# A change to a kernel

A Trainium2 kernel in Tile. Each change is traced through the code before it is run; then its result is given, and at the end why.

## The inputs

From the reference program:

~~~python
D_MODEL = 1024
BATCH = 1
SEQ = 256
DEPTH = 2
MIX_WIDTH = D_MODEL
SGU_CHUNK = 128
SGU_WIDTH = MIX_WIDTH // 2
SGU_GROUPS = 4
SGU_GROUP_DIM = SGU_WIDTH // SGU_GROUPS
ATT_WIDTH = MIX_WIDTH - SGU_WIDTH
ATT_HEAD_DIM = 64
ATT_HEADS = ATT_WIDTH // ATT_HEAD_DIM
IDX_HEADS = 4
IDX_HEAD_DIM = 64
TOPK_MAX = 256
ROPE_THETA = 500000.0
ROPE_FRACTION = 4
D_FF = 2816
Q_BLOCK = 128
RMS_EPS = 1e-6
N_MOD = 9
OFF_SGU_U = 0
OFF_SGU_V = OFF_SGU_U + SGU_WIDTH
OFF_Q = OFF_SGU_V + SGU_WIDTH
OFF_K = OFF_Q + ATT_WIDTH
OFF_V = OFF_K + ATT_WIDTH
OFF_IQ = OFF_V + ATT_WIDTH
OFF_IK = OFF_IQ + IDX_HEADS * IDX_HEAD_DIM
OFF_IW = OFF_IK + IDX_HEAD_DIM
PROJ_WIDTH = OFF_IW + IDX_HEADS
GRID_W = 64
CTX_LEN = 256
N_MIXERS = 2
N_ATTN_LAYERS = (DEPTH + N_MIXERS - 1) // N_MIXERS
N_LRU_LAYERS = DEPTH // N_MIXERS
HEAD_DIM = 64
N_HEADS = D_MODEL // HEAD_DIM
N_KV_HEADS = 4
GQA_GROUP = N_HEADS // N_KV_HEADS
WINDOW = 128
BLOCK = 128
ROPE_BASE = 10000.0
D_RNN = 1280
CONV_W = 4
def setup_inputs(seed=0):
    out = dict(first_inputs(seed))
    for name, value in second_inputs(seed + 1).items():
        if name != "x":
            out[name + "_2"] = value
    return out
def setup_inputs(seed=0):
    import zlib
    import numpy as np
    out = dict(_drawn_inputs(seed))
    spreads = {}
    factors = {'ada_b': 3.473,
     'norm_ffn1': 8.0,
     'norm_mix': 5.043,
     'sgu_b': 8.0,
     'norm_ffn2': 8.0,
     'final_norm': 8.068,
     'attn_sink_2': 64.0,
     'lru_conv_b_2': 18.49,
     'lru_b_a_2': 200.0,
     'lru_b_i_2': 200.0,
     'ada_b_2': 6.196,
     'norm_g_2': 3.566,
     'lru_w_a_2': 6.678,
     'lru_w_i_2': 3.135}
    for name, (base, spread) in spreads.items():
        noise = np.random.default_rng([zlib.crc32(name.encode()), seed]).standard_normal(out[name].shape)
        drawn = base * np.exp(spread * noise) if base else spread * noise
        out[name] = __import__('jax').numpy.asarray(drawn.astype(out[name].dtype))
    for name, factor in factors.items():
        out[name] = (out[name] * factor).astype(out[name].dtype)
    return out
~~~

## The kernel

This version passes the check below. Parts that the changes do not touch are left out, as marked.

~~~python
from contextlib import ExitStack
import numpy as np
import concourse.bass as bass
import concourse.tile as tile
from concourse import mybir
from concourse._compat import with_exitstack
F = mybir.dt.float32
FR = mybir.dt.float32r
I32 = mybir.dt.int32
AF = mybir.ActivationFunctionType
OP = mybir.AluOpType
AX = mybir.AxisListType
D = 1024
S = 256
# ... lines 15 to 52 left out
        self.fn, self.chunks, self.pe, self.needs, self.gives, self.glue = fn, chunks, pe, needs, gives, glue
class Chunk:
    def __init__(self, parts, dims, use=None, pre=None, plain=False):
        self.parts, self.dims, self.use, self.pre, self.plain = parts, dims, use, pre, plain
# ... lines 57 to 66 left out
class Builder:
    LS, LT, RAW, HI = 4, 6, 5, 5
    CG = 2
# ... lines 70 to 87 left out
    def g(self, dt=F):
        return self.p_g.tile([128, 1024], dt, name=self.name("g"), tag="g")
    def h(self, dt=F):
        return self.p_h.tile([128, 512], dt, name=self.name("h"), tag="h")
    def sm(self):
        return self.p_sm.tile([128, 32], F, name=self.name("s"), tag="s")
    def ps(self):
        return self.p_ps.tile([128, 512], F, name=self.name("ps"), tag="ps")
    def st(self, out, fn, chunks=(), pe=0.0, needs=(), gives=(), glue=False):
        out.append(Step(fn, list(chunks), pe, list(needs), list(gives), glue))
# ... lines 98 to 116 left out
        nc.scalar.copy(out=hi[:, :n], in_=ch.raw[:, :n])
# ... lines 118 to 200 left out
        self.nc.scalar.copy(out=hi, in_=src)
# ... lines 202 to 213 left out
    def setup(self):
# ... lines 215 to 218 left out
        for j, nm in enumerate(("c", "c_2", "c_ctx_2")):
            src = t[nm] if nm == "c_ctx_2" else t[nm][0]
            nc.scalar.dma_start(out=cc[8 * j:8 * j + 8, :128], in_=src.rearrange("(k p) -> k p", p=128))
        self.ident = cst[:, C_ID:C_ID + 128]
# ... lines 223 to 227 left out
        one = self.h()
# ... lines 229 to 246 left out
    def setup_vecs(self, i, parts):
        nc = self.nc
        rows = self.h()
# ... lines 250 to 259 left out
        nc.scalar.copy(out=self.vcol[i], in_=p[:, :n])
# ... lines 261 to 268 left out
        for tt in range(2):
            self.nc.sync.dma_start(out=self.xr[:, tt], in_=self.t["x"][0, tt * 128:(tt + 1) * 128, :])
    def setup_rope(self):
# ... lines 272 to 288 left out
        for out, quarter in ((self.rsin, 0.0), (self.rcos, 0.25)):
# ... lines 290 to 295 left out
            src = an[:, :16]
            for cpart in (c1, c2, c3):
                nc.vector.scalar_tensor_tensor(out=rr, in0=kk, scalar=-cpart, in1=src, op0=OP.mult, op1=OP.add)
                src = rr
# ... lines 300 to 304 left out
    def setup_ctx(self):
        nc, t = self.nc, self.t
        nc.gpsimd.dma_start(out=self.cr, in_=t["ctx_2"][0].rearrange("(t p) d -> p t d", p=128))
        self.sink = self.const(16, "sink")
        sk = t["attn_sink_2"]
        nc.gpsimd.dma_start(out=self.sink, in_=bass.AP(tensor=sk.tensor, offset=sk.offset, ap=[[0, 128], [1, 16]]))
    def setup_lru(self):
        nc, t = self.nc, self.t
        rows = self.h()
# ... lines 314 to 322 left out
        self.rows = rows
    def setup_lru2(self):
        nc, rows = self.nc, self.rows
        self.rows = None
# ... lines 327 to 354 left out
    def ada_sums(self, w, j, c0, st, bias=None):
# ... lines 356 to 382 left out
        nc, st = self.nc, {}
# ... lines 384 to 401 left out
        self.st(out, sums, pe=0.45, needs=[], gives=[((id(dst), 0), 1.5)])
        self.st(out, fin, pe=0.45, needs=[(id(dst), 0)], gives=[((id(dst), 1), 1.0)])
        return out
    def ada_row(self, w, b, j, c0, kind, dst, gain=None):
        nc, st = self.nc, {}
# ... lines 407 to 412 left out
        self.st(out, parts, gives=[((id(dst), 0), 3.0)])
# ... lines 414 to 427 left out
        self.st(out, fin, pe=0.9, needs=[(id(dst), 0)], gives=[((id(dst), 1), 1.5)])
        return out
    def ada_both(self, w, j, kind, b, g, dsts):
        nc, out, st = self.nc, [], {}
# ... lines 432 to 458 left out
        self.st(out, fin, pe=0.9, needs=[(id(dsts), 0)], gives=[((id(d), 1), 1.0) for d in dsts])
# ... lines 460 to 472 left out
        self.st(out, fn, pe=1.8, needs=[(id(src), 1)], gives=[((id(dst), 1), 1.5)])
# ... lines 474 to 485 left out
    def norm(self, x, A, SH, hT, e, vec_events=False):
        nc = self.nc
        chains, trs = [], []
        for tt in range(2):
# ... lines 490 to 496 left out
            def tr(tt=tt, st=st):
# ... lines 498 to 500 left out
                ts = slice(tt * 128, (tt + 1) * 128)
                for half in range(2):
                    p = self.blocks_T(h[:, half * 512:(half + 1) * 512], 4).rearrange("p (k t) -> p k t", k=4)
                    v = self.h().rearrange("p (k t) -> p k t", k=4)
                    for k in range(4):
                        a, b = [z[0][:, 4 * half + k:4 * half + k + 1] for z in (A, SH)]
                        if k < 2:
                            nc.vector.tensor_scalar(out=v[:, k], in0=p[:, k], scalar1=a, scalar2=b,
                                                    op0=OP.mult, op1=OP.add)
                        else:
                            nc.scalar.activation(out=v[:, k], in_=p[:, k], func=AF.Identity, scale=a, bias=b)
                    self.put_split(hT[half][:, :, ts], hT[2 + half][:, :, ts], v)
# ... lines 513 to 516 left out
    def in_pair(self, out, w, c0, hT, done, needs=(), gives=()):
        st = {}
        for h in range(2):
            ch = Chunk([(None, w[h * 512:(h + 1) * 512, c0:c0 + 256].rearrange("(k p) c -> p k c", p=128))], (4, 256))
            def fn(h=h, ch=ch):
                if h == 0:
                    st["p"] = self.ps().rearrange("p (m t) -> p m t", m=2)
                mm, p = self.nc.tensor.matmul, st["p"]
                xh, xl = hT[h], hT[2 + h]
                for m in range(2):
                    cs = slice(m * 128, (m + 1) * 128)
# ... lines 528 to 539 left out
    def tok_chunks(self, out, w, r0, nk, c0, n, src, done, needs=(), gives=()):
        st = {}
        for q in range(nk // 2):
            rows = slice(r0 + q * 256, r0 + (q + 1) * 256)
            ch = Chunk([(None, w[rows, c0:c0 + n].rearrange("(k p) c -> p k c", p=128))], (2, n))
            def fn(q=q, ch=ch):
                if q == 0:
                    st["p"] = [self.ps(), self.ps()]
                mm = self.nc.tensor.matmul
                for kk in range(2):
                    k = q * 2 + kk
                    xh, xl = src(k)
                    for tt in range(2):
                        ts = slice(tt * 128, (tt + 1) * 128)
# ... lines 554 to 561 left out
    def out_mm(self, acc, ch, ah, al, tt, first, last):
        mm = self.nc.tensor.matmul
        ts = slice(tt * 128, (tt + 1) * 128)
        for c in range(2):
            cs = slice(c * 512, (c + 1) * 512)
# ... lines 567 to 569 left out
        for c in range(2):
            cs = slice(c * 512, (c + 1) * 512)
            mm(acc[2 * tt + c], al[:, ts], ch.hi[:, cs], start=False, stop=last)
    def out_steps(self, w, order, act, e, finish, gives, tail=4):
        per, acc = [], []
        nk = len(order)
        chs = {k: Chunk([(None, w[k * 128:(k + 1) * 128, :])], (D,)) for k in order}
        def use(k, tts):
            if k == order[0] and 0 in tts:
                acc[:] = [self.ps() for _ in range(4)]
            for tt in tts:
                self.out_mm(acc, chs[k], act[k][0], act[k][1], tt, k == order[0], k == order[-1])
                if k == order[-1]:
# ... lines 583 to 585 left out
        for k in order[:nk - tail]:
            out = []
            self.st(out, lambda k=k: use(k, (0, 1)), [chs[k]], 2.65, needs=[(e, "a", k)])
            per.append(out)
        last = []
        for tt in range(2):
            for k in order[nk - tail:]:
                self.st(last, lambda tt=tt, k=k: use(k, (tt,)), [chs[k]] if tt == 0 else [], 1.32,
                        needs=[(e, "a", k)], gives=[gives(tt)] if k == order[-1] else (), glue=tt + k > order[nk - tail])
        return per, last
    def add_gated(self, x, y, tt, G):
        nc = self.nc
        for c in range(2):
            cs = slice(c * 512, (c + 1) * 512)
            u = self.h()
            nc.vector.tensor_tensor(out=u, in0=y[c], in1=G[0][:, cs], op=OP.mult)
            nc.vector.tensor_tensor(out=x[:, tt, cs], in0=x[:, tt, cs], in1=u, op=OP.add)
    def add_normed(self, x, y, tt, G):
# ... lines 604 to 608 left out
        nc.vector.tensor_tensor(out=ss[:, 2:3], in0=ss[:, 0:1], in1=ss[:, 1:2], op=OP.add)
        r = self.rstd(ss[:, 2:3])
        for c in range(2):
            cs = slice(c * 512, (c + 1) * 512)
            u = self.h()
            nc.vector.scalar_tensor_tensor(out=u, in0=y[c], scalar=r, in1=G[0][:, cs], op0=OP.mult, op1=OP.mult)
            nc.vector.tensor_tensor(out=x[:, tt, cs], in0=x[:, tt, cs], in1=u, op=OP.add)
# ... lines 616 to 618 left out
    def put_act(self, act, k, src):
        ah, al = self.act_tile()
        self.put_split(ah, al, src)
# ... lines 622 to 625 left out
        out, st = [], {}
# ... lines 627 to 636 left out
    def sqrelu_pair(self, w1, hT, act, e, i, needs):
        nc = self.nc
        out = []
        def got(p):
            r = self.h().rearrange("p (m t) -> p m t", m=2)
            nc.scalar.activation(out=r, in_=p, func=AF.Relu)
# ... lines 643 to 646 left out
    def mlp(self, pair, w_in, w_out, hT, e, finish, gives):
        n = w_out.shape[0] // 256
        act = [None] * (2 * n)
        per, last = self.out_steps(w_out, list(range(2 * n)), act, e, finish, gives)
        out = []
        for i in range(n):
# ... lines 653 to 655 left out
            if i >= 2:
                for k in (2 * i - 4, 2 * i - 3):
                    if k < 2 * n - 4:
                        out += per[k]
        return out + last
    def ctx_out(self, out, w, r0, nk, act, y, first, needs, gives):
        nc = self.nc
        def done(c):
            def fn(p):
                cs = slice(c * 512, (c + 1) * 512)
                if first and c == 0:
                    y[:] = [self.g(), self.g()]
                for tt in range(2):
                    if first:
                        nc.scalar.copy(out=y[tt][:, cs], in_=p[tt])
                    else:
                        nc.vector.tensor_tensor(out=y[tt][:, cs], in0=y[tt][:, cs], in1=p[tt], op=OP.add)
# ... lines 673 to 678 left out
    def ctx_mlp(self, w1, w2, hT, y, e):
        out = []
        n, per = DFF2 // 256, self.CG
        for g in range(n // per):
            act = [None] * (2 * per)
            for i in range(per):
                out += self.sqrelu_pair(w1[:, g * per * 256:(g + 1) * per * 256], hT, act, (e, g), i,
                                        [(e, "T", 0), (e, "T", 1)] if g + i == 0 else ())
            if g == n // per - 1:
                self.st(out, hT.clear)
            self.ctx_out(out, w2, g * per * 256, 2 * per, act, y, g == 0, [((e, g), "a", 2 * per - 1)], [((e, "y"), 1.5)])
        return out
    def rope16(self, t, n, tt):
# ... lines 692 to 703 left out
        tt_(out=x2, in0=d, in1=e, op=OP.add)
    def blocks_T(self, src, n):
        p = self.ps()
        for j in range(n):
            self.nc.tensor.transpose(p[:, j * 128:(j + 1) * 128], src[:, j * 128:(j + 1) * 128], self.ident)
        return p
    def mix(self, l, hT, e, finish, gives):
        nc, t = self.nc, self.t
        w = t["mix_w_in"][l]
        out, st = [], {}
        Q0, K0, V0, I0 = 1024, 1536, 2048, 2560
        tsl = [slice(0, 128), slice(128, 256)]
        def prep_sgu():
            raw = self.h().rearrange("p (g s) -> p g s", g=4)
            nc.gpsimd.dma_start(out=raw, in_=t["sgu_w"][l].rearrange("g t s -> t g s"))
            bs = self.h()
            b = t["sgu_b"][l]
            nc.gpsimd.dma_start(out=bs, in_=bass.AP(tensor=b.tensor, offset=b.offset, ap=[[0, 128], [1, 512]]))
            st["sw"], st["bs"] = raw, bs.rearrange("p (g s) -> p g s", g=4)
        def sgu_T():
            p = self.blocks_T(st["sw"].rearrange("p g s -> p (g s)"), 4)
# ... lines 725 to 742 stand in the diff
                i = self.h().rearrange("p (n k) -> p n k", k=64)
                nc.scalar.copy(out=i[:, :5], in_=p[tt][:, :320].rearrange("p (n k) -> p n k", k=64))
                wi = self.sm()
                nc.scalar.copy(out=wi[:, :4], in_=p[tt][:, 320:324])
                self.rope16(i, 5, tt)
                nc.vector.tensor_copy(out=i[:, 5], in_=i[:, 4])
                st["i"].append(i)
                st["wi"].append(wi)
        def got_qk(key):
            def got(p):
                st[key + "t"] = []
                for tt in range(2):
                    q = self.h().rearrange("p (n k) -> p n k", k=64)
                    nc.scalar.copy(out=q, in_=p[tt].rearrange("p (n k) -> p n k", k=64))
                    self.rope16(q, 8, tt)
                    st[key + "t"].append(q)
            return got
        def got_v(p):
            st["v"] = self.g().rearrange("p (t c) -> p t c", t=2)
            for tt in range(2):
                nc.scalar.copy(out=st["v"][:, tt], in_=p[tt])
        def got_va(p):
            st["va"] = self.g().rearrange("p (t c) -> p t c", t=2)
            for tt in range(2):
# ... lines 767 to 778 stand in the diff
            sc = self.h()
# ... lines 780 to 786 stand in the diff
                    wi = st["wi"][tt][:, 2 * m + a:2 * m + a + 1]
                    if m + a == 0:
                        nc.vector.tensor_scalar(out=sc[:, :n], in0=r[:, a, :n], scalar1=wi, scalar2=None, op0=OP.mult)
                    else:
                        nc.vector.scalar_tensor_tensor(out=sc[:, :n], in0=r[:, a, :n], scalar=wi, in1=sc[:, :n],
                                                       op0=OP.mult, op1=OP.add)
            dg = sc[:, n - 128:n]
            nc.vector.tensor_tensor(out=dg, in0=dg, in1=self.low, op=OP.add)
            st[f"sc{tt}"] = sc
        def topk(tt):
            n = 128 * (tt + 1)
            sc = st[f"sc{tt}"]
            for r in range(8):
                m8 = self.sm()
                nc.vector.max(out=m8[:, :8], in_=sc[:, :n])
                nc.vector.match_replace(out=sc[:, :n], in_to_replace=m8[:, :8], in_values=sc[:, :n], imm_value=-BIG)
# ... lines 803 to 821 stand in the diff
            sc = st[f"sc{tt}"]
            P = [self.g().rearrange("p (h k) -> p h k", k=n) for _ in range(tt + 1)]
            hp = 1024 // n
            mx = self.sm()
            for b in range(8 // per):
# ... lines 827 to 835 stand in the diff
            for i, pt in enumerate(P):
                nc.vector.tensor_reduce(out=mx[:, i * hp:(i + 1) * hp], in_=pt, axis=AX.X, op=OP.max)
            nc.vector.tensor_scalar(out=mx[:, 8:16], in0=mx[:, :8], scalar1=-1.0, scalar2=None, op0=OP.mult)
            for h in range(8):
                pt = P[h // hp][:, h % hp]
                nc.scalar.activation(out=pt, in_=pt, func=AF.Exp, bias=mx[:, 8 + h:9 + h], accum_out=mx[:, 16 + h:17 + h])
            nc.vector.reciprocal(out=mx[:, 24:32], in_=mx[:, 16:24])
            for h in range(8):
                pt = P[h // hp][:, h % hp]
                nc.vector.tensor_scalar(out=pt, in0=pt, scalar1=mx[:, 24 + h:25 + h], scalar2=None, op0=OP.mult)
            st[f"P{tt}"] = P
            st[f"sc{tt}"] = None
        def p_T(m):
            st[f"pt{m}"] = []
            for a in range(2):
                h = 2 * m + a
                p = self.ps()
                P0, P1 = st["P0"][0], st["P1"][h // 4]
                nc.tensor.transpose(p[:, 0:128], P0[:, h], self.ident)
# ... lines 855 to 864 stand in the diff
            for j in range(3):
                for a in range(2):
                    rows = slice(a * 64, a * 64 + 64)
                    h = 2 * m + a
                    pt = st[f"pt{m}"][a]
                    v = st["v"][:, j // 2, h * 64:(h + 1) * 64]
                    os = slice(128, 256) if j else slice(0, 128)
                    nc.tensor.matmul(o[rows, os], v, pt[:, j * 128:(j + 1) * 128], start=j < 2, stop=j != 1,
                                     skip_group_check=True)
            st[f"pt{m}"] = None
            if m % 2 == 0:
                st["at"] = self.act_tile()
            ah, al = st["at"]
# ... lines 878 to 885 left out
        def sgu(i):
            ah, al = self.act_tile()
            mp = self.ps().rearrange("p (j c t) -> p j c t", j=2, c=2)
# ... lines 889 to 894 left out
            zz = z.rearrange("p (j c t) -> p j c t", j=2, c=2)
            for j in range(2):
                nc.vector.tensor_tensor(out=zz[:, j], in0=mp[:, j],
                                        in1=st["bs"][:, 2 * i + j, None, :].to_broadcast([128, 2, 128]), op=OP.add)
            z = z.rearrange("p (m t) -> p m t", m=2)
            nc.vector.tensor_tensor(out=z, in0=z, in1=st[f"u{i}"], op=OP.mult)
            st[f"u{i}"] = None
            self.put_act(act, 2 * i, z)
        act = [None] * 8
        ht = self.of_h(hT)
        hn = [(e, "T", 0), (e, "T", 1)]
# ... lines 906 to 921 stand in the diff
        self.st(out, lambda: scores(1), pe=3.5, needs=[E("k1"), E("qT")], gives=[(E("P1"), 10.0)])
        self.in_pair(out, w, 0, hT, got_u(0), gives=[(E("u0"), 0.8)])
        self.st(out, lambda: scores(0), pe=1.8, needs=[E("k0")], gives=[(E("P0"), 8.0)])
        self.in_pair(out, w, 256, hT, got_u(1), gives=[(E("u1"), 0.8)])
        self.st(out, hT.clear)
        self.st(out, sgu_T, pe=0.5, needs=[E("sw")], gives=[(E("swT"), 1.0)])
        self.st(out, lambda: sgu(0), pe=1.0, needs=[E("u0"), E("swT")], gives=[(E("a", j), 3.0) for j in range(2)])
        self.st(out, lambda: sgu(1), pe=1.0, needs=[E("u1")], gives=[(E("a", 2 + j), 3.0) for j in range(2)])
        for m in range(5):
            if m < 4:
                self.st(out, lambda m=m: p_T(m), pe=0.7, needs=[E("P1"), E("P0")], gives=[(E("pt", m), 1.0)])
            if m:
                self.st(out, lambda m=m - 1: pv(m), pe=0.7, needs=[E("pt", m - 1)], gives=[(E("a", 3 + m), 1.3)])
        self.st(out, st.clear)
        per, last = self.out_steps(t["mix_w_out"][l], list(range(8)), act, e, finish, gives)
        for s in per:
            out += s
        return out + last
    def rope64(self, tab, dst, src, n, tt):
# ... lines 941 to 943 left out
        w = self.h()[:, :n * 64].rearrange("p (n a b k) -> p n a b k", n=n, a=2, b=2)
        s5 = src.rearrange("p n (a b k) -> p n a b k", a=2, b=2)
        for b in range(2):
            for a in range(2):
                nc.vector.tensor_tensor(out=w[:, :, a, b], in0=s5[:, :, a, 1 - b],
                                        in1=s[:, None, a, b].to_broadcast([128, n, 16]), op=OP.mult)
        nc.vector.tensor_tensor(out=dst, in0=src, in1=c, op=OP.mult)
        nc.vector.tensor_tensor(out=dst, in0=dst, in1=w.rearrange("p n a b k -> p n (a b k)"), op=OP.add)
    def attn(self, hT, is_x, kv, e, finish, gives, y=None):
        nc, t = self.nc, self.t
        w = t["attn_w_qkv_2"][0]
# ... lines 955 to 966 stand in the diff
                nc.scalar.copy(out=v[:, tt], in_=p[tt][:, 256:512])
                kd = self.h().rearrange("p (n r k) -> p n r k", n=4, r=2)
                src = p[tt][:, :256].rearrange("p (n k) -> p n k", k=64)
                if is_x:
                    self.rope64(st["rope"], kd[:, :, 0], src, 4, tt)
                else:
                    nc.scalar.copy(out=kd[:, :, 0], in_=src)
                nc.vector.tensor_copy(out=kd[:, :, 1], in_=kd[:, :, 0])
                st["kd"].append(kd)
            kv.append((ks, v))
        def k_T():
# ... lines 978 to 986 stand in the diff
                st[f"qt{c}"] = []
                for tt in range(2):
                    q = self.h().rearrange("p (n k) -> p n k", k=64)
                    src = p[tt].rearrange("p (n k) -> p n k", k=64)
                    if is_x:
                        self.rope64(st["rope"], q, src, 8, tt)
                    else:
                        nc.scalar.copy(out=q, in_=src)
                    st[f"qt{c}"].append(q)
            return got
        def q_T(c):
            q = self.g().rearrange("p (m t) -> p m t", m=4)
            for tt in range(2):
                p = self.blocks_T(st[f"qt{c}"][tt].rearrange("p n k -> p (n k)"), 4).rearrange("p (m t) -> p m t", m=4)
                nc.scalar.activation(out=q[:, :, tsl[tt]], in_=p, func=AF.Copy, scale=0.125)
            st[f"qt{c}"] = None
            st[f"q{c}"] = q
        def scores(j, tt):
            src = kv[::-1] if is_x else kv
            n = 256 * len(src)
            per = 512 // n
            mx = self.sm()
            banks = []
            for b in range(4 // per):
# ... lines 1011 to 1020 stand in the diff
                    nc.vector.tensor_tensor(out=o, in0=o, in1=self.up if tt else self.low, op=OP.add)
                nc.vector.tensor_reduce(out=mx[:, b * per:(b + 1) * per], in_=p, axis=AX.X, op=OP.max)
                banks.append(p)
            sk = self.sink[:, 4 * j:4 * j + 4]
            nc.vector.tensor_tensor(out=mx[:, 0:4], in0=mx[:, 0:4], in1=sk, op=OP.max)
            nc.vector.tensor_scalar(out=mx[:, 4:8], in0=mx[:, 0:4], scalar1=-1.0, scalar2=None, op0=OP.mult)
            nc.vector.tensor_tensor(out=mx[:, 8:12], in0=sk, in1=mx[:, 4:8], op=OP.add)
            nc.scalar.activation(out=mx[:, 8:12], in_=mx[:, 8:12], func=AF.Exp)
            P = []
            for i in range(4):
                if i % per == 0:
                    P.append(self.h().rearrange("p (h k) -> p h k", k=n))
                nc.scalar.activation(out=P[-1][:, i % per], in_=banks[i // per][:, i % per], func=AF.Exp,
                                     bias=mx[:, 4 + i:5 + i], accum_out=mx[:, 12 + i:13 + i])
            nc.vector.tensor_tensor(out=mx[:, 12:16], in0=mx[:, 12:16], in1=mx[:, 8:12], op=OP.add)
            nc.vector.reciprocal(out=mx[:, 16:20], in_=mx[:, 12:16])
            for i in range(4):
                pt = P[i // per][:, i % per]
                nc.vector.tensor_scalar(out=pt, in0=pt, scalar1=mx[:, 16 + i:17 + i], scalar2=None, op0=OP.mult)
            st[f"P{j}{tt}"] = [P[i // per][:, i % per] for i in range(4)]
        def p_T(j, tt):
            nk = 4 if is_x else 2
            if tt == 0:
                st[f"PT{j}"] = [(self.g() if is_x else self.h()).rearrange("p (k t) -> p k t", t=256) for _ in range(4)]
            for i in range(4):
                p = self.blocks_T(st[f"P{j}{tt}"][i], nk)
                pv_ = p[:, :nk * 128].rearrange("p (k t) -> p k t", t=128)
                o = st[f"PT{j}"][i][:, :nk, tsl[tt]]
                if i % 2:
                    nc.vector.tensor_copy(out=o, in_=pv_)
                else:
                    nc.scalar.copy(out=o, in_=pv_)
            st[f"P{j}{tt}"] = None
        def pv(j):
            src = kv[::-1] if is_x else kv
            nk = 2 * len(src)
            ah, al = self.act_tile()
            for mm_ in range(2):
                o = self.ps()
                for k in range(nk):
                    for a in range(2):
                        v = src[k // 2][1][:, k % 2, j * 64:(j + 1) * 64]
# ... lines 1063 to 1075 left out
        E = lambda *k: (e,) + k
        z = 1.0 if is_x else 0.5
        self.tok_chunks(out, w, 0, KT, 1024, 512, ht, got_kv, needs=[E("T", 0), E("T", 1)], gives=[(E("kt"), 5.0)])
        self.tok_chunks(out, w, 0, KT, 0, 512, ht, got_q(0), gives=[(E("q0"), 5.0)])
        self.st(out, k_T, pe=0.9, needs=[E("kt")])
        self.tok_chunks(out, w, 0, KT, 512, 512, ht, got_q(1), gives=[(E("q1"), 5.0)])
        self.st(out, lambda: q_T(0), pe=0.9, needs=[E("q0")], gives=[(E("qT0"), 1.5)])
        self.st(out, hT.clear)
        self.st(out, lambda: q_T(1), pe=0.9, needs=[E("q1")], gives=[(E("qT1"), 1.5)])
        for n in range(9):
            if n < 8:
                j, tt = n // 2, n % 2
                self.st(out, lambda j=j, tt=tt: scores(j, tt), pe=3.5 * z, needs=[E(f"qT{j // 2}"), "kv"] if is_x else
                        [E(f"qT{j // 2}")], gives=[(E("P", j, tt), 7.0)])
            if n:
                j, tt = (n - 1) // 2, (n - 1) % 2
                self.st(out, lambda j=j, tt=tt: p_T(j, tt), pe=1.8 * z, needs=[E("P", j, tt)], gives=[(E("PT", j, tt), 1.5)])
                if tt:
                    self.st(out, lambda j=j: pv(j), pe=3.3 * z, needs=[E("PT", j, 0), E("PT", j, 1)],
                            gives=[(E("a", 2 * j + i), 1.5) for i in range(2)])
# ... lines 1096 to 1099 left out
        self.st(out, clear, gives=[] if is_x else [("kv", 0.0)])
        if not is_x:
            self.ctx_out(out, t["attn_w_o_2"][0], 0, 8, act, y, True, [E("a", k) for k in range(8)], [((e, "y"), 1.0)])
            return out
        per, last = self.out_steps(t["attn_w_o_2"][0], list(range(8)), act, e, finish, gives)
        for s in per:
            out += s
        return out + last
    def lru(self, hT, is_x, carry, e, finish, gives):
        nc, t = self.nc, self.t
        w = t["lru_w_in_2"][0]
        out, st = [], {"sc": {}}
        col = lambda nm, j: self.lv[:, self.lvo[nm] + j:self.lvo[nm] + j + 1]
        act = [None] * 10
        def got_rec(n):
            def got(p):
                u = self.h().rearrange("p (m t) -> p m t", m=2)
                for m in range(2):
                    c = 2 * n + m
                    tap = lambda j: col("cw", 10 * j + c)
                    nc.vector.tensor_scalar(out=u[:, m], in0=p[:, m], scalar1=tap(2),
                                            scalar2=col("cb", c), op0=OP.mult, op1=OP.add)
                    for j, lo, hi in ((0, 2, 256), (1, 1, 256), (3, 0, 255)):
                        sh = j - 2
                        nc.vector.scalar_tensor_tensor(out=u[:, m, lo:hi], in0=p[:, m, lo + sh:hi + sh], scalar=tap(j),
                                                       in1=u[:, m, lo:hi], op0=OP.mult, op1=OP.add)
# ... lines 1126 to 1129 left out
        def gates(n, d, ch):
            def fn():
                ux = st[f"x{n}"]
                for mat, bias in ((0, "ba"), (1, "bi")):
                    if d == 0:
                        st[f"{bias}{n}"] = self.g().rearrange("p (d m t) -> p d m t", d=2, m=2)
                    p = self.ps().rearrange("p (m t) -> p m t", m=2)
                    for m in range(2):
                        cs = slice(m * 128, (m + 1) * 128)
# ... lines 1139 to 1151 left out
        def decay(n):
            r = st[f"ba{n}"]
            a = st[f"a{n}"] = self.g().rearrange("p (d m t) -> p d m t", d=2, m=2)
            for d in range(2):
                for m in range(2):
                    c = 10 * d + 2 * n + m
                    nc.scalar.activation(out=a[:, d, m], in_=r[:, d, m], func=AF.Exp, scale=self.kl[:, c:c + 1])
                    nc.scalar.activation(out=r[:, d, m], in_=r[:, d, m], func=AF.Tanh, scale=self.kl[:, 20 + c:21 + c])
        def scan(n):
            a, r, i = st.pop(f"a{n}"), st.pop(f"ba{n}"), st.pop(f"bi{n}")
            nc.scalar.activation(out=r, in_=r, func=AF.Sqrt, scale=-1.0)
            nc.vector.scalar_tensor_tensor(out=r, in0=a, scalar=1.0, in1=r, op0=OP.add, op1=OP.mult)
            nc.vector.tensor_tensor(out=i, in0=i, in1=r, op=OP.mult)
            for d in range(2):
                c0 = 10 * d + 2 * n
                for m in range(2):
                    v = (lambda z: z[:, d, m, ::-1]) if d else (lambda z: z[:, d, m])
                    nc.vector.tensor_tensor_scan(out=v(r), data0=v(a), data1=v(i), op0=OP.mult, op1=OP.add,
# ... lines 1170 to 1172 left out
            if is_x:
                y = st[f"y{n}"] = self.h().rearrange("p (m t) -> p m t", m=2)
                nc.vector.tensor_tensor(out=y, in0=r[:, 0], in1=r[:, 1], op=OP.add)
# ... lines 1176 to 1182 left out
        E = lambda *k: (e,) + k
        def rec(n):
            o = []
            self.in_pair(o, w, DRNN + n * 256, hT, got_rec(n), needs=[E("T", 0), E("T", 1)] if n == 0 else (),
                         gives=[(E("u", n), 6.0)])
            return o
        def gate_mm(n):
            o = []
            for d in range(2):
                ch = Chunk([(slice(mat, mat + 1), t[nm][0, d, n].rearrange("(k p) c -> p k c", p=128)[:, None])
                            for mat, nm in ((0, "lru_w_a_2"), (1, "lru_w_i_2"))], (2, 2, 256))
                self.st(o, gates(n, d, ch), [ch], 2.65, needs=[E("u", n)])
            return o
        def tail(n):
            o = []
            self.st(o, lambda: decay(n))
            self.st(o, lambda: scan(n), needs=["carry"] if is_x and n == 0 else (), gives=[(E("y", n), 9.0)] +
                    ([("carry", 6.0)] if not is_x and n == 4 else []))
            return o
        def gate(n):
            o = []
            self.in_pair(o, w, n * 256, hT, got_gate(n), needs=[E("y", n)],
                         gives=[(E("a", 2 * n + j), 3.0) for j in range(2)])
# ... lines 1206 to 1222 left out
        per, last = self.out_steps(t["lru_w_out_2"][0], list(range(10)), act, e, finish, gives)
        for s in per:
            out += s
        return out + last
    def build(self, upto=99):
# ... lines 1228 to 1233 left out
        for l in range(2):
            for j, nm in enumerate(("ffn1", "mix", "ffn2")):
                w, b = t["ada_w"][l], ("ada_b", "ada_b1")[l]
                A, SH, G = cell(), cell(), cell()
                steps = (self.ada_cols(w, 3 * j + 1, 0, "scale", (b, 3 * j + 1), ("norm_" + nm, l), A) +
                         [None] + self.ada_cols(w, 3 * j, 0, "copy", (b, 3 * j), None, SH))
                steps = [steps[:steps.index(None)], steps[steps.index(None) + 1:],
                         self.ada_row(w, t["ada_b"][l], 3 * j + 2, 0, "copy" if nm == "mix" else "half", G)]
                xs.append(((A, SH, G), steps, nm, l))
        cs = []
        for l in range(2):
            for j, nm in enumerate(("attn" if l == 0 else "lru", "mlp")):
                w, ng = t["ada_w_2"][l], t["norm_g_2"][l]
                b, g = "ada_b_2", f"norm_g_2{l}"
                A, SH, G, cA, cSH, cG, gx, gc = [cell() for _ in range(8)]
                if (l, j) == (1, 1):
                    steps = [self.ada_cols(w, 3 * j + 1, 8, "scale", (b, 6 * l + 3 * j + 1), (g, 2 * j), A),
                             self.ada_cols(w, 3 * j, 8, "copy", (b, 6 * l + 3 * j), None, SH)]
                else:
                    steps = [self.ada_both(w, 3 * j + 1, "scale", (b, 6 * l + 3 * j + 1), (g, 2 * j), (A, cA)),
                             self.ada_both(w, 3 * j, "copy", (b, 6 * l + 3 * j), None, (SH, cSH))]
                if l == 0:
                    steps.append(self.ada_both(w, 3 * j + 2, "copy", (b, 3 * j + 2), (g, 2 * j + 1), (gx, gc)))
                else:
                    steps.append(self.ada_row(w, t["ada_b_2"][l], 3 * j + 2, 8, "gate", G, ng[2 * j + 1]))
                xs.append(((A, SH, G, gx), steps, nm, l))
                cs.append(((cA, cSH, cG, gc), nm))
        cs.pop()
        fill = []
        for i, ((A, SH, G, gc), nm) in enumerate(cs):
# ... lines 1264 to 1286 left out
        self.st(main, self.load_x, gives=[(("x0", "x", 0), 0.0), (("x0", "x", 1), 0.0)])
        main += self.adas(*vec(0, "AS"))
        late, late2 = [], []
        self.st(late, self.vecs_late, pe=0.3)
        self.st(late, self.setup_rope)
        self.st(late, self.setup_ctx, gives=[(("c0", "x", 0), 4.0), (("c0", "x", 1), 4.0)])
        self.st(late, self.setup_lru)
        for i in range(n):
            cells, _, nm, l = xs[i]
# ... lines 1296 to 1335 left out
        for tt in range(2):
# ... lines 1337 to 1343 left out
        for tt in range(2):
# ... lines 1345 to 1372 left out
~~~

## The check

Each version is built for the chip and then run in the instruction-level simulator with its race detector on. The run must end, and the outputs must be finite and agree with the reference within bounds. A version can fail by a data race, a semaphore race, a deadlock, NaN or inf, wrong values, a read of memory that it has not written, or a refusal by the build. The simulator fills memory that was never written with NaN and refuses most reads of bytes that still belong to an earlier tile. Tile gives a tile its slot at its first write; tiles of one tag take their slots in the order in which the code first writes them, while other ready work may be reordered; a deadlock over slots is found when the kernel is built.

## Change 1, to the kernel above

~~~diff
--- before.py
+++ after.py
@@ -725,18 +725,6 @@
             wT = st["sw"] = self.h().rearrange("p (g s) -> p g s", g=4)
             nc.vector.scalar_tensor_tensor(out=wT, in0=self.up[:, None, :].to_broadcast([128, 4, 128]), scalar=0.0,
                                            in1=p.rearrange("p (g s) -> p g s", g=4), op0=OP.is_ge, op1=OP.mult)
-        def prep_i():
-            ik = self.h().rearrange("p (a k) -> p a k", a=2)
-            nc.gpsimd.memset(ik[64:128, 0], 0.0)
-            nc.gpsimd.memset(ik[0:64, 1], 0.0)
-            st["ik"] = ik
-        def prep_k():
-            st["k"] = []
-            for _ in range(2):
-                k = self.g().rearrange("p (m a k) -> p m a k", m=2, a=2)
-                nc.gpsimd.memset(k[64:128, :, 0], 0.0)
-                nc.gpsimd.memset(k[0:64, :, 1], 0.0)
-                st["k"].append(k)
         def got_i(p):
             st["i"], st["wi"] = [], []
             for tt in range(2):
@@ -767,12 +755,12 @@
                 nc.scalar.activation(out=st["va"][:, tt], in_=p[tt], func=AF.Gelu)
         def idx_T():
             st["iq"] = self.h().rearrange("p (m t) -> p m t", m=2)
+            st["ik"] = self.h()
             for tt in range(2):
                 i = st["i"][tt].rearrange("p n k -> p (n k)")
                 p = self.blocks_T(i, 3)
                 nc.scalar.copy(out=st["iq"][:, :, tsl[tt]], in_=p[:, :256].rearrange("p (m t) -> p m t", m=2))
-                nc.vector.tensor_copy(out=st["ik"][0:64, 0, tsl[tt]], in_=p[0:64, 256:384])
-                nc.vector.tensor_copy(out=st["ik"][64:128, 1, tsl[tt]], in_=p[64:128, 256:384])
+                nc.scalar.copy(out=st["ik"][:, tsl[tt]], in_=p[:, 256:384])
             st["i"] = None
         def idx_score(tt):
             n = 128 * (tt + 1)
@@ -780,7 +768,8 @@
             for m in range(2):
                 p = self.ps().rearrange("p (a k) -> p a k", a=2)
                 for a in range(2):
-                    nc.tensor.matmul(p[:, a, :n], st["iq"][:, m, tsl[tt]], st["ik"][:, a, :n], start=True, stop=True)
+                    rows = slice(a * 64, a * 64 + 64)
+                    nc.tensor.matmul(p[:, a, :n], st["iq"][rows, m, tsl[tt]], st["ik"][rows, :n], start=True, stop=True)
                 r = self.h().rearrange("p (a k) -> p a k", a=2)
                 nc.scalar.activation(out=r[:, :, :n], in_=p[:, :, :n], func=AF.Relu)
                 for a in range(2):
@@ -803,19 +792,13 @@
             nc.vector.tensor_scalar(out=sc[:, :n], in0=sc[:, :n], scalar1=-1e38, scalar2=NEG, op0=OP.is_gt, op1=OP.mult)
             dg = sc[:, n - 128:n]
             nc.vector.tensor_tensor(out=dg, in0=dg, in1=self.low, op=OP.add)
-        def k_T():
+        def heads_T(key, scale):
+            z = self.g().rearrange("p (m t) -> p m t", m=4)
             for tt in range(2):
-                p = self.blocks_T(st["kt"][tt].rearrange("p n k -> p (n k)"), 4).rearrange("p (m t) -> p m t", m=4)
-                for j in range(2):
-                    nc.vector.tensor_copy(out=st["k"][j][0:64, :, 0, tsl[tt]], in_=p[0:64, 2 * j:2 * j + 2])
-                    nc.scalar.copy(out=st["k"][j][64:128, :, 1, tsl[tt]], in_=p[64:128, 2 * j:2 * j + 2])
-            st["kt"] = None
-        def q_T():
-            st["q"] = self.g().rearrange("p (m t) -> p m t", m=4)
-            for tt in range(2):
-                p = self.blocks_T(st["qt"][tt].rearrange("p n k -> p (n k)"), 4).rearrange("p (m t) -> p m t", m=4)
-                nc.scalar.activation(out=st["q"][:, :, tsl[tt]], in_=p, func=AF.Copy, scale=0.125)
-            st["qt"] = None
+                p = self.blocks_T(st[key + "t"][tt].rearrange("p n k -> p (n k)"), 4).rearrange("p (m t) -> p m t", m=4)
+                nc.scalar.activation(out=z[:, :, tsl[tt]], in_=p, func=AF.Copy, scale=scale)
+            st[key] = z
+            st[key + "t"] = None
         def scores(tt):
             n = 128 * (tt + 1)
             per = 512 // n
@@ -827,9 +810,8 @@
                 p = self.ps().rearrange("p (h k) -> p h k", k=n)
                 for j in range(per):
                     h = b * per + j
-                    m, a = h // 2, h % 2
-                    nc.tensor.matmul(p[:, j], st["q"][:, m, tsl[tt]], st["k"][m // 2][:, m % 2, a, :n],
-                                     start=True, stop=True)
+                    m, rows = h // 2, slice(h % 2 * 64, h % 2 * 64 + 64)
+                    nc.tensor.matmul(p[:, j], st["q"][rows, m, tsl[tt]], st["k"][rows, m, :n], start=True, stop=True)
                 h0 = b * per
                 nc.vector.tensor_tensor(out=P[h0 // hp][:, h0 % hp:h0 % hp + per], in0=p,
                                         in1=sc[:, None, :n].to_broadcast([128, per, n]), op=OP.add)
@@ -855,10 +837,7 @@
                 nc.tensor.transpose(p[:, 128:256], P1[:, h % 4, 0:128], self.ident)
                 nc.tensor.transpose(p[:, 256:384], P1[:, h % 4, 128:256], self.ident)
                 pt = self.h()
-                if a:
-                    nc.vector.tensor_copy(out=pt[:, :384], in_=p[:, :384])
-                else:
-                    nc.scalar.copy(out=pt[:, :384], in_=p[:, :384])
+                nc.scalar.copy(out=pt[:, :384], in_=p[:, :384])
                 st[f"pt{m}"].append(pt)
         def pv(m):
             o = self.ps()
@@ -906,16 +885,14 @@
         E = lambda *k: (e,) + k
         self.tok_chunks(out, w, 0, KT, I0, 324, ht, got_i, needs=hn, gives=[(E("i"), 4.5)])
         self.tok_chunks(out, w, 0, KT, K0, 512, ht, got_qk("k"), gives=[(E("kt"), 5.5)])
-        self.st(out, prep_i)
         self.st(out, idx_T, pe=0.7, needs=[E("i")], gives=[(E("iT"), 1.5)])
         self.tok_chunks(out, w, 0, KT, Q0, 512, ht, got_qk("q"), gives=[(E("qt"), 5.5)])
         self.st(out, lambda: idx_score(1), pe=2.0, needs=[E("iT")])
         self.st(out, lambda: idx_score(0), pe=1.0)
-        self.st(out, prep_k)
         self.st(out, lambda: topk(1), gives=[(E("k1"), 9.0)])
-        self.st(out, k_T, pe=0.9, needs=[E("kt")])
+        self.st(out, lambda: heads_T("k", 1.0), pe=0.9, needs=[E("kt")])
         self.tok_chunks(out, w, 0, KT, V0, 512, ht, got_v)
-        self.st(out, q_T, pe=0.9, needs=[E("qt")], gives=[(E("qT"), 1.2)])
+        self.st(out, lambda: heads_T("q", 0.125), pe=0.9, needs=[E("qt")], gives=[(E("qT"), 1.2)])
         self.st(out, lambda: topk(0), gives=[(E("k0"), 6.0)])
         self.st(out, prep_sgu, gives=[(E("sw"), 4.0)])
         self.tok_chunks(out, w, 0, KT, 512, 512, ht, got_va)
@@ -955,12 +932,7 @@
         out, st = [], {}
         tsl = [slice(0, 128), slice(128, 256)]
         def got_kv(p):
-            ks = []
-            for _ in range(2):
-                k = self.g().rearrange("p (m a k) -> p m a k", m=2, a=2)
-                nc.gpsimd.memset(k[64:128, :, 0], 0.0)
-                nc.gpsimd.memset(k[0:64, :, 1], 0.0)
-                ks.append(k)
+            ks = self.g().rearrange("p (j t) -> p j t", j=4)
             v = self.h().rearrange("p (t c) -> p t c", t=2)
             st["kd"] = []
             for tt in range(2):
@@ -978,9 +950,7 @@
             ks = kv[-1][0]
             for tt in range(2):
                 p = self.blocks_T(st["kd"][tt].rearrange("p n r k -> p (n r k)"), 4).rearrange("p (m t) -> p m t", m=4)
-                for j in range(2):
-                    nc.vector.tensor_copy(out=ks[j][0:64, :, 0, tsl[tt]], in_=p[0:64, 2 * j:2 * j + 2])
-                    nc.scalar.copy(out=ks[j][64:128, :, 1, tsl[tt]], in_=p[64:128, 2 * j:2 * j + 2])
+                nc.scalar.copy(out=ks[:, :, tsl[tt]], in_=p)
             st["kd"] = None
         def got_q(c):
             def got(p):
@@ -1011,10 +981,10 @@
                 p = self.ps().rearrange("p (h k) -> p h k", k=n)
                 for i in range(per):
                     h = 4 * j + b * per + i
-                    m, a = h // 2, h % 2
-                    q = st[f"q{m // 4}"][:, m % 4, tsl[tt]]
+                    m, rows = h // 2, slice(h % 2 * 64, h % 2 * 64 + 64)
+                    q = st[f"q{m // 4}"][rows, m % 4, tsl[tt]]
                     for s, (ks, _) in enumerate(src):
-                        nc.tensor.matmul(p[:, i, s * 256:(s + 1) * 256], q, ks[j // 2][:, j % 2, a],
+                        nc.tensor.matmul(p[:, i, s * 256:(s + 1) * 256], q, ks[rows, j],
                                          start=True, stop=True)
                 if is_x:
                     o = p[:, 0, (1 - tt) * 128:(2 - tt) * 128]
~~~

### Trace

1. Hunks in order.
   - `prep_i` and `prep_k` go: two memsets on an "h" tile, and two per each of two "g" tiles, all on gpsimd.
   - `idx_T`: `st["ik"]` becomes one [128, 512] "h" tile, filled by a full-height scalar copy.
   - `idx_score`: each matmul takes 64 rows of `iq` and `ik`, into one "ps" tile.
   - `k_T` and `q_T` merge into `heads_T(key, scale)`: one "g" tile each.
   - `scores(tt)` in `mix`: 64-row operands into one "ps" tile.
   - `p_T`: both copies now run on scalar.
   - The step list drops the two prep steps and calls `heads_T`.
   - `got_kv` and `k_T` in `attn`: `ks` is one "g" tile viewed as [128, 4, 256].
   - `scores(j, tt)` in `attn`: 64-row operands.

2. Names and first writers. `st["ik"]` is set in `idx_T` and written by `nc.scalar.copy(out=st["ik"][:, tsl[tt]], in_=p[:, 256:384])`: columns 0–127 at tt=0, 128–255 at tt=1. It is read as `[rows, :n]` with n = 256 or 128, so never past column 255. `st["k"]` and `st["q"]` are set by `st[key] = z`, with z fully written (4 × 256 = 1024 columns). `got_qk` writes `st["kt"]` and `st["qt"]`, which are the keys that `st[key + "t"]` reads. No unwritten read follows from these lines.

3. Do the rows still hold the right values without the zeros? In `got_i`, `i[:, :5]` holds four index queries and one key, and `nc.vector.tensor_copy(out=i[:, 5], in_=i[:, 4])` doubles the key. `blocks_T(i, 3)` covers 384 columns, so the third block holds the key on partitions 0–63 and again on 64–127. The old padded product summed 128 rows with 64 zeros; the new one sums the 64 live rows. For a=0 it is head 2m, for a=1 head 2m+1, matching `wi` at `2 * m + a`. The arithmetic is the same.

4. `mix` heads. Transposed block m holds heads 2m on partitions 0–63 and 2m+1 on 64–127, for q and k alike. With h=5: m=2, rows 64–127, both from head 5. In the old text `k[m // 2][:, m % 2, a]` named the same head. The values agree.

5. `attn` heads. `kd` is n=4, r=2, with `kd[:, :, 1]` copied from `kd[:, :, 0]`, so block j of the transpose holds kv head j on both halves. `ks[rows, j]` has the needed head whichever half q lies in. `nc.scalar.copy(out=ks[:, :, tsl[tt]], in_=p)` fills all four blocks in two trips. Values agree here too.

6. Slots. Each of `mix` and `attn` takes one fewer "g" tile for keys, and `ik` keeps one "h" tile. First writes move from the memsets to the transposed copies. The pool sizes are in left-out lines, so no total is formed; demand does not grow. Removed gpsimd memsets take with them only the waits of the copies that overwrote the same tiles.

7. Operand legality. The 64-row operands start at partition 0 or 64, and both operands of a matmul start at the same one. The Trainium skill allows start partitions 0/32/64/96 for the row tile. Outputs are fp32, 128 partitions, at most 512 columns. The build has no printed ground to refuse.

8. Now where the products land. In `idx_score(1)`, which the step list places first, n=256, and `p = self.ps().rearrange("p (a k) -> p a k", a=2)` is one 2 KiB bank. m=0, a=0: `iq[0:64, 0, 128:256]` against `ik[0:64, :256]`, writing columns 0–255 of p. m=0, a=1: `iq[64:128, 0, 128:256]` against `ik[64:128, :256]`, writing columns 256–511 of the same p. The first occupies array rows 0–63, the second rows 64–127. Does anything keep these two apart in time?

9. Their operands were both ready after `idx_T`; neither reads the other's output, and no accumulation joins them. The only order left is the TensorE queue. The Trainium skill (TensorE: Matmul & The Clock Gate) says matmuls in distinct row groups run concurrently, starting about 4 ns apart, although they start and complete in program order. Completion order does not stop the two streams overlapping in time.

10. Is overlap into one bank harmless because the columns differ? The Trainium skill (PSUM — Partial Sum Buffer) says different row tiles may not access one bank at the same time, that software must synchronise them, and that on bank × quadrant the result is a collision error at 4 or more fp32 columns per matmul. Here each writes 256 columns over all four quadrants. Disjoint columns do not help. Tile's dependency tracking gives two TensorE instructions queue order only and does not cover two row tiles, and here both live in one `p`. The suspicion stands: a PSUM bank conflict.

11. In the version before, the pair used `st["iq"][:, m, tsl[tt]]` and `st["ik"][:, a, :n]`, all 128 rows, so both were the same full-height row tile and could not overlap this way. The zero padding was what closed it.

12. Same pattern elsewhere. `scores(1)` in `mix`: n=256, per=2, b=0 gives h=0 (rows 0–63) and h=1 (rows 64–127) into `p[:, 0]` and `p[:, 1]` of one bank; the last trip b=3 does so with h=6, 7. `scores(0)`: n=128, per=4, heads 0–3 alternate rows in one bank. `attn` on the context: n=256, per=2, i=0 and 1 alternate rows in one bank. `attn` on x: n=512, per=1, one head per bank, with both `s` trips on the same rows, so that case is clear.

13. `pv` in `mix`, unchanged, writes `o[rows, os]` for two row halves of the output. Those are column tiles on disjoint partitions, with the contraction over all 128 rows; different column tiles may share a bank, so it is a different case.

14. `p_T`: scalar reads `p[:, :384]`, written by three transposes, into `pt[:, :384]`. Both are covered; load moves from VectorE to ScalarE.

15. Weighing. Values, coverage, slots and legality hold by steps 2–7. The one fault is step 10, met at the first pair of matmuls in `idx_score(1)` and repeated in both `scores` functions. The pair is issued back to back with nothing between, so overlap is close to certain. The forecast is that the race detector will report unordered TensorE writes from two row tiles into one PSUM bank.

Verdict before the run: it fails with a data race (chance of passing: 8 in 100).

### Result

The version failed with a data race.

~~~text
PsumBankConflict: PSUM bank conflict (core 0): PE WRITE(ps543_3039) and the earlier PE WRITE(ps543_3039) both use PSUM bank 1, partitions 0-31, and nothing orders them: the earlier instruction is PE instruction #1680 and engine PE is only synchronized with PE instructions through #1631. PSUM collision: two Tensor Engine matmuls from different row tiles (stationary operands at SBUF partitions 0 and 64, tiling mode 64x128) write the same PSUM bank quadrant (partitions 0-127 and 0-127) without ordering. The PE array runs different row tiles of one tiling mode concurrently; on trn2 this is NRT error 1004 (PSUM_COLLISION) at 4 or more fp32 columns per matmul and silently wrong sums at 1-2 columns.
Prior Instruction I-3040 :  PE Matmult out=[dt.float32@ps543_3039_set:[[512, 128], [1, 256]]] in=[dt.float32@h515_2918_set:[[512, 64], [1, 256]], dt.float32@h514_2917_set+128:[[512, 64], [1, 128]]] start_tensor_calc=True stop_tensor_calc=True tile_size=(64, 128) tile_position=(0, 0) 
Current Instruction I-3041 :  PE Matmult out=[dt.float32@ps543_3039_set+256:[[512, 128], [1, 256]]] in=[dt.float32@h515_2918_set+32768:[[512, 64], [1, 256]], dt.float32@h514_2917_set+32896:[[512, 64], [1, 128]]] start_tensor_calc=True stop_tensor_calc=True tile_size=(64, 128) tile_position=(64, 0)  update:S[PE_49]+=2
~~~

## Trying a fix

Steps 8 to 10 found this fault: I-3040 and I-3041 write ps543_3039 at offsets 0 and 256 from row tiles (0, 0) and (64, 0). Step 12 names the two `scores` functions. Every PSUM tile must take one row half only.

~~~diff
--- before.py
+++ after.py
@@ -767,10 +767,10 @@
             sc = self.h()
             for m in range(2):
-                p = self.ps().rearrange("p (a k) -> p a k", a=2)
+                r = self.h().rearrange("p (a k) -> p a k", a=2)
                 for a in range(2):
+                    p = self.ps()
                     rows = slice(a * 64, a * 64 + 64)
-                    nc.tensor.matmul(p[:, a, :n], st["iq"][rows, m, tsl[tt]], st["ik"][rows, :n], start=True, stop=True)
-                r = self.h().rearrange("p (a k) -> p a k", a=2)
-                nc.scalar.activation(out=r[:, :, :n], in_=p[:, :, :n], func=AF.Relu)
+                    nc.tensor.matmul(p[:, :n], st["iq"][rows, m, tsl[tt]], st["ik"][rows, :n], start=True, stop=True)
+                    nc.scalar.activation(out=r[:, a, :n], in_=p[:, :n], func=AF.Relu)
                 for a in range(2):
                     wi = st["wi"][tt][:, 2 * m + a:2 * m + a + 1]
@@ -810,9 +810,9 @@
                 p = self.ps().rearrange("p (h k) -> p h k", k=n)
                 for j in range(per):
-                    h = b * per + j
+                    h = b // 2 * hp + 2 * j + b % 2
                     m, rows = h // 2, slice(h % 2 * 64, h % 2 * 64 + 64)
                     nc.tensor.matmul(p[:, j], st["q"][rows, m, tsl[tt]], st["k"][rows, m, :n], start=True, stop=True)
-                h0 = b * per
-                nc.vector.tensor_tensor(out=P[h0 // hp][:, h0 % hp:h0 % hp + per], in0=p,
+                o = P[b // 2].rearrange("p (m a) k -> p a m k", a=2)[:, b % 2]
+                nc.vector.tensor_tensor(out=o, in0=p,
                                         in1=sc[:, None, :n].to_broadcast([128, per, n]), op=OP.add)
             for i, pt in enumerate(P):
@@ -981,5 +981,5 @@
                 p = self.ps().rearrange("p (h k) -> p h k", k=n)
                 for i in range(per):
-                    h = 4 * j + b * per + i
+                    h = 4 * j + b + i * (4 // per)
                     m, rows = h // 2, slice(h % 2 * 64, h % 2 * 64 + 64)
                     q = st[f"q{m // 4}"][rows, m % 4, tsl[tt]]
@@ -990,5 +990,6 @@
                     o = p[:, 0, (1 - tt) * 128:(2 - tt) * 128]
                     nc.vector.tensor_tensor(out=o, in0=o, in1=self.up if tt else self.low, op=OP.add)
-                nc.vector.tensor_reduce(out=mx[:, b * per:(b + 1) * per], in_=p, axis=AX.X, op=OP.max)
+                mb = mx[:, 0:4].rearrange("p (i b) -> p b i", i=per)[:, b]
+                nc.vector.tensor_reduce(out=mb, in_=p, axis=AX.X, op=OP.max)
                 banks.append(p)
             sk = self.sink[:, 4 * j:4 * j + 4]
@@ -1001,5 +1002,5 @@
                 if i % per == 0:
                     P.append(self.h().rearrange("p (h k) -> p h k", k=n))
-                nc.scalar.activation(out=P[-1][:, i % per], in_=banks[i // per][:, i % per], func=AF.Exp,
+                nc.scalar.activation(out=P[-1][:, i % per], in_=banks[i % len(banks)][:, i // len(banks)], func=AF.Exp,
                                      bias=mx[:, 4 + i:5 + i], accum_out=mx[:, 12 + i:13 + i])
             nc.vector.tensor_tensor(out=mx[:, 12:16], in0=mx[:, 12:16], in1=mx[:, 8:12], op=OP.add)
~~~

Every PSUM tile now receives one head parity, so one row tile. In `mix`, `hp` is 2 × `per`, so even and odd heads fill alternate slots of `P[b // 2]`. On the context, banks hold heads 0, 2 and 1, 3, and maxima return to head order. `idx_score` writes four PSUM tiles per call instead of two, each read before the next is written; no other count grows. Strided views and head order are the remaining risks, both small. Chance of passing: 88 in 100.

The patched version passed the check.

The run confirms that separate PSUM tiles in the three score functions remove the conflict and keep the values; it was not run on a chip. The patch cures the fault and keeps the 64-row operands; it gives up the joint Relu.

"must take one row half only" is too strong: ordering would also do. "Every PSUM tile" holds for the three functions. "no other count grows" is false: Relu activations double to four. "each read before the next is written" is not enforced.

## Why change 1 failed

The deciding rule is in the message and in the PSUM page that step 10 cites: different row tiles of one tiling mode may not write one bank × quadrant at once, disjoint columns included, and software must order them. Before the change, 128-row operands made each pair one row tile.

A chip would be harmed: error 1004 was measured at 4 or more columns, and each matmul of the reported pair writes 256.

The trace in hindsight. Steps 8 to 10 decided it, and step 11 names what protected the earlier version.

Recounted: n = 256 gives columns 0–255 and 256–511; per = 2 in `mix` `scores(1)` ends at b = 3 with heads 6 and 7; per = 4 in `scores(0)`; x `attn` has per = 1, one head per bank. Those hold. One sentence of step 6 is false, without bearing on the verdict: the old copies wrote other partitions of the tiles than the memsets did, so they did not overwrite the zeros, and it was the 128-row matmuls reading those zeros that depended on the memsets.

Step 12's further places, the same sharing in `mix` `scores` and the context `attn`, were not reported by a run of their own; the patched version has the sharing in neither. Step 6 left the pool totals open because the sizes are left out.

To carry over. When a change puts matmuls on different row tiles, for instance by cutting 128-row operands to 64-row halves, check that two of them never write the same PSUM bank × quadrant with nothing but TensorE queue order between them, even in disjoint columns.
